# A change to a kernel

A Trainium2 kernel in Tile. Each change is traced through the code before it is run; then its result is given, and at the end why.

## The inputs

From the reference program:

~~~python
D_MODEL = 1024
BATCH = 1
SEQ = 512
DEPTH = 1
HEAD_DIM = 64
N_HEADS = D_MODEL // HEAD_DIM
DIL_HEADS = N_HEADS // 2
SB_HEADS = N_HEADS - DIL_HEADS
DIL_WIDTH = DIL_HEADS * HEAD_DIM
SB_WIDTH = SB_HEADS * HEAD_DIM
QKV_WIDTH = 3 * DIL_WIDTH + 3 * SB_WIDTH
DILATED_BRANCHES = ((128, 1), (512, 4), (2048, 16))
ROPE_DIM = HEAD_DIM // 4
ROPE_THETA = 500000.0
Q_BLOCK = 128
PEER_HEADS = 8
N_SUBKEYS = 128
N_EXPERTS = N_SUBKEYS * N_SUBKEYS
PEER_KEY_DIM = 256
PEER_TOPK = 16
TOKEN_BLOCK = 128
LN_EPS = 1e-5
DEEPNORM_ALPHA = (2.0 * DEPTH) ** 0.25
DEEPNORM_BETA = (8.0 * DEPTH) ** -0.25
kernel_name = "hybrid_dilated_stickbreak_peer_deepnorm"
_drawn_inputs = setup_inputs
def setup_inputs(seed: int = 0) -> dict:
    key = jax.random.key(seed)
    ks = jax.random.split(key, 12)
    f32 = jnp.float32
    x = jax.random.normal(ks[0], (BATCH, SEQ, D_MODEL), f32)
    col_scale = jnp.concatenate([
        jnp.ones((2 * DIL_WIDTH,), f32), jnp.full((DIL_WIDTH,), DEEPNORM_BETA, f32),
        jnp.ones((2 * SB_WIDTH,), f32), jnp.full((SB_WIDTH,), DEEPNORM_BETA, f32)])
    w_in = jax.random.normal(ks[1], (DEPTH, D_MODEL, QKV_WIDTH), f32) * (D_MODEL ** -0.5) * col_scale
    w_out = jax.random.normal(ks[2], (DEPTH, D_MODEL, D_MODEL), f32) * (D_MODEL ** -0.5) * DEEPNORM_BETA
    ln1_g = 1.0 + 0.02 * jax.random.normal(ks[3], (DEPTH, D_MODEL), f32)
    ln1_b = 0.02 * jax.random.normal(ks[4], (DEPTH, D_MODEL), f32)
    peer_wq = jax.random.normal(ks[5], (DEPTH, D_MODEL, PEER_HEADS * PEER_KEY_DIM), f32) * (D_MODEL ** -0.5)
    peer_sub_keys = jax.random.normal(ks[6], (DEPTH, PEER_HEADS, 2, N_SUBKEYS, PEER_KEY_DIM // 2), f32) \
        * ((PEER_KEY_DIM // 2) ** -0.5)
    peer_u = jax.random.normal(ks[7], (DEPTH, N_EXPERTS, D_MODEL), f32) * (D_MODEL ** -0.5)
    peer_v = jax.random.normal(ks[8], (DEPTH, N_EXPERTS, D_MODEL), f32) * DEEPNORM_BETA * (PEER_HEADS ** -0.5)
    ln2_g = 1.0 + 0.02 * jax.random.normal(ks[9], (DEPTH, D_MODEL), f32)
    ln2_b = 0.02 * jax.random.normal(ks[10], (DEPTH, D_MODEL), f32)
    return {"x": x, "w_in": w_in, "w_out": w_out, "ln1_g": ln1_g, "ln1_b": ln1_b,
            "peer_wq": peer_wq, "peer_sub_keys": peer_sub_keys, "peer_u": peer_u,
            "peer_v": peer_v, "ln2_g": ln2_g, "ln2_b": ln2_b}
def setup_inputs(seed=0):
    import zlib
    import numpy as np
    out = dict(_drawn_inputs(seed))
    spreads = {}
    factors = {}
    for name, (base, spread) in spreads.items():
        noise = np.random.default_rng([zlib.crc32(name.encode()), seed]).standard_normal(out[name].shape)
        drawn = base * np.exp(spread * noise) if base else spread * noise
        out[name] = __import__('jax').numpy.asarray(drawn.astype(out[name].dtype))
    for name, factor in factors.items():
        out[name] = (out[name] * factor).astype(out[name].dtype)
    return out
~~~

## The kernel

This version passes the check below.

~~~python
from contextlib import ExitStack
from itertools import cycle
import numpy as np
import concourse.bass as bass
import concourse.tile as tile
from concourse import mybir
from concourse._compat import with_exitstack
F32 = mybir.dt.float32
F32R = mybir.dt.float32r
BF16 = mybir.dt.bfloat16
I32 = mybir.dt.int32
U32 = mybir.dt.uint32
AF = mybir.ActivationFunctionType
OP = mybir.AluOpType
AX = mybir.AxisListType
PSUM = bass.MemoryType.PSUM
P = 128
S = 512
D = 1024
KD = D // P
NT = S // P
HD = 64
NH = 8
PH = 8
TOPK = 16
NSEL = PH * TOPK
ALPHA = float(np.float32(2.0 ** 0.25))
EPS = 1e-5
NEG = -1.0e30
FMIN = -3.0e38
CUTS = [16, 8, 5, 4, 3, 2, 2, 2] + [1] * 8
OFFS = [sum(CUTS[:i]) for i in range(16)]
NCAND = sum(CUTS)
def make_consts():
    half = 8
    inv_freq = (np.float32(500000.0) ** (-np.arange(half, dtype=np.float32) * np.float32(2.0) / np.float32(16))).astype(np.float32)
    ang = np.arange(S, dtype=np.float32)[:, None] * inv_freq[None, :]
    c, s_ = np.cos(ang), np.sin(ang)
    cs = np.concatenate([c, c, -s_, s_], axis=1).astype(np.float32)
    cs = np.ascontiguousarray(cs.reshape(NT, P, 32).transpose(1, 0, 2))
    t = np.arange(P)[:, None]
    s = np.arange(P)[None, :]
    blocks = []
    for delta in range(NT - 1, -1, -1):
        d = delta * P + t - s
        mult = ((d >= 0) & (d <= 128)).astype(np.float64) + ((d >= 0) & (d % 4 == 0)) + ((d >= 0) & (d % 16 == 0))
        with np.errstate(divide="ignore"):
            blocks.append(np.where(mult > 0, -np.log(mult), -NEG))
    mask_a = np.concatenate(blocks, axis=1).astype(np.float32)
    mask_b = np.where(t < s, 0.0, NEG).astype(np.float32)
    tri = np.where(t >= s, -1.0, 0.0).astype(np.float32)
    offs = np.array(OFFS, np.float32)
    doff = np.diff(np.array([0] + OFFS, np.float32))
    iota = np.arange(16, dtype=np.float32)
    small = np.concatenate([offs, doff, iota, np.arange(P, dtype=np.float32)])
    small = np.ascontiguousarray(np.broadcast_to(small[None, :], (P, 48 + P)).astype(np.float32))
    return {"c_cs": cs, "c_maska": mask_a, "c_maskb": mask_b, "c_tri": tri, "c_small": small,
            "c_ident": np.eye(P, dtype=np.float32)}
PARTS = (0,), (1, 2, 3)
SPAN = slice(0, P), slice(P, S)
ND = S - 2 * P
GRP = 16
NG32 = ND // GRP
CG = 8
TG = 4
LEAD = 32
KT = 6
MIXB = (2, 1, 2)
PRE0 = 40
HSTEP = 3
GSTEP = 24
GBUF = 3
GB1, GB2 = 5, 4
NG = 4 * P
GEND = P - 8
WBUF = 4
GST = 64
MAGIC = 12582912.0
PRE = 2 * P - 8
@with_exitstack
def build(ctx, nc, tc, a):
    def open_pool(stack, name, side, bufs=1, space=None):
        kw = {"space": space} if space is not None else {}
        return stack.enter_context(tc.tile_pool(name=name, bufs=bufs, side=side, **kw))
    const = open_pool(ctx, "const", "left")
    keep = open_pool(ctx, "keep", "left")
    ps_h = open_pool(ctx, "ps_h", "left", 2, PSUM)
    front = ctx.enter_context(ExitStack())
    ps_f = open_pool(front, "ps_f", "right", 1, PSUM)
    gat = open_pool(ctx, "gat", "right")
    rqs = ExitStack()
    rp = open_pool(rqs, "rp", "right")
    xsp = open_pool(rqs, "xsp", "right")
    wsp = open_pool(rqs, "wsp", "right")
    rq = open_pool(rqs, "rq", "right")
    wst = open_pool(ctx, "wst", "left", 2)
    qs = ExitStack()
    qkv = open_pool(qs, "qkv", "left")
    work = open_pool(qs, "work", "left", 2)
    qws = ExitStack()
    qw = open_pool(qws, "qw", "left")
    def high(pool, src, shape, nm, bufs=2):
        hi = pool.tile(shape, F32R, name=nm + "h", bufs=bufs)
        lo = pool.tile(shape, F32R, name=nm + "l", bufs=bufs)
        nc.scalar.activation(hi, src, AF.Copy)
        return hi, lo
    def low(src, parts):
        nc.vector.tensor_sub(parts[1], src, parts[0].bitcast(F32))
    def mm3(ps, ah, al, bh, bl, first, last, **kw):
        nc.tensor.matmul(ps, ah, bh, start=first, stop=False, **kw)
        nc.tensor.matmul(ps, ah, bl, start=False, stop=False, **kw)
        nc.tensor.matmul(ps, al, bh, start=False, stop=last, **kw)
    def wload(src, shape):
        w = wst.tile(shape, F32, name="w", bufs=WBUF)
        nc.sync.dma_start(w, src)
        parts = high(wsp, w, shape, "w")
        low(w, parts)
        return parts
    def bank(nm):
        return (ps_h if nm == "h" else ps_f).tile([P, 512], F32, name=nm, bufs={"h": 2, "mm": 3}.get(nm, 1))
    def half_stats(r, st, i):
        nc.vector.bn_stats(st[:, i], r[:, i * 512:(i + 1) * 512])
    def stats_tile():
        return keep.tile([P, 2, 6], F32, name="st", bufs=4)
    def stats(st):
        mv = keep.tile([P, 2], F32, name="mv", bufs=2)
        nc.vector.bn_aggr(mv, st.rearrange("p a b -> p (a b)"))
        w = keep.tile([P, 4], F32, name="lw", bufs=2)
        nc.vector.tensor_scalar_add(w[:, 0:1], mv[:, 1:2], EPS)
        nc.scalar.activation(w[:, 1:2], w[:, 0:1], AF.Ln)
        nc.scalar.activation(w[:, 2:3], w[:, 1:2], AF.Exp, scale=-0.5)
        nc.vector.tensor_mul(w[:, 3:4], w[:, 2:3], w[:, 2:3])
        nc.vector.tensor_mul(w[:, 3:4], w[:, 3:4], w[:, 0:1])
        nc.vector.tensor_scalar(w[:, 3:4], w[:, 3:4], -0.5, 1.5, op0=OP.mult, op1=OP.add)
        nc.vector.tensor_mul(w[:, 2:3], w[:, 2:3], w[:, 3:4])
        return mv, w[:, 2:3]
    def transpose4(src):
        tr = bank("tr").rearrange("p (j t) -> p j t", j=4)
        for j in range(4):
            nc.tensor.transpose(tr[:, j], src[:, j * P:(j + 1) * P], ident)
        return tr
    nc.scalar.preload_act_table_set("natural_log_exp_and_others")
    ones = const.tile([P, 1], F32, name="ones")
    nc.vector.memset(ones, 1.0)
    x2 = keep.tile([P, NT, D], F32, name="x2")
    gate0 = keep.tile([P, NSEL], F32, name="gate0")
    eidx = keep.tile([P, NSEL], I32, name="eidx")
    hg = keep.tile([P, NSEL], F32, name="hg")
    gate1 = keep.tile([P, NSEL], F32, name="gate1")
    eidx1 = keep.tile([P, NSEL], I32, name="eidx1")
    hg1 = keep.tile([P, NSEL], F32, name="hg1")
    gd = tc.dram_tile([P, P // CG, NG32 - 1, CG, GRP], F32, name="gd")
    xh = xsp.tile([P, KD, S], F32R, name="x2h")
    xl = xsp.tile([P, KD, S], F32R, name="x2l")
    x0f = xsp.tile([P, KD, P], F32, name="x0f")
    kA = qkv.tile([P, 4, S], F32, name="kA")
    kB = qkv.tile([P, 4, S], F32, name="kB")
    qA, qB = {}, {}
    v = qkv.tile([P, NT, D], F32, name="v")
    ident = const.tile([P, P], F32, name="c_ident")
    cs = const.tile([P, NT, 32], F32, name="c_cs")
    small = const.tile([P, 48 + P], F32, name="c_small")
    iota = small[:, 48:]
    def xs(tb, k):
        sl = slice(tb * P, (tb + 1) * P)
        return xh[:, k, sl], xl[:, k, sl]
    def xm(pair, k):
        return xh[:, k, SPAN[pair]], xl[:, k, SPAN[pair]]
    def um(ps, n):
        return ps.rearrange("p (b t) -> p b t", b=n)
    def load_x(pair, k):
        t = qw.tile([P, 3 * P], F32, name="xt", bufs=2)[:, :P * len(PARTS[pair])]
        nc.sync.dma_start(t, a["xT"][:, k, SPAN[pair]])
        return t
    def split_x(pair, k, t):
        h, l = xm(pair, k)
        nc.scalar.activation(h, t, AF.Copy)
        nc.vector.tensor_sub(l, t, h.bitcast(F32))
    def rotary(q, tb):
        c_ = cs[:, tb, None, :]
        t1 = qw.tile([P, NH, 16], F32, name="t1")
        t2 = qw.tile([P, NH, 16], F32, name="t2")
        nc.vector.tensor_mul(t1, q[:, :, 0:16], c_[:, :, 0:16].to_broadcast([P, NH, 16]))
        nc.vector.tensor_mul(t2[:, :, 0:8], q[:, :, 8:16], c_[:, :, 16:24].to_broadcast([P, NH, 8]))
        nc.vector.tensor_mul(t2[:, :, 8:16], q[:, :, 0:8], c_[:, :, 24:32].to_broadcast([P, NH, 8]))
        nc.vector.tensor_add(q[:, :, 0:16], t1, t2)
    def turn(q, dst):
        tr = bank("tr").rearrange("p (j t) -> p j t", j=4)
        for j in range(4):
            nc.tensor.transpose(tr[:, j], q[:, 2 * j:2 * j + 2].rearrange("p h d -> p (h d)"), ident)
        nc.scalar.activation(dst, tr, AF.Copy)
    def project_in(pair):
        tbs = PARTS[pair]
        n = len(tbs)
        for g, (kind, dst, scale) in enumerate((("rot", kA, 1.0), ("tok", 0, 1.0), ("rot", qA, -0.125), ("t", kB, 1.0),
                                                ("tok", 512, 1.0), ("t", qB, 0.125))):
            if isinstance(dst, dict):
                dst[pair] = qkv.tile([P, 4, n * P], F32, name=f"q{'AB'[dst is qB]}{pair}")
                dst = dst[pair]
            elif kind != "tok":
                dst = dst[:, :, SPAN[pair]]
            pst = None if kind == "t" and pair else [bank("mm") for _ in range(n)]
            wd, kn = (256, 4) if kind == "t" else (512, 2)
            for i in range(4):
                ch, kq = (i // 2, i % 2) if kind == "t" else (0, i)
                src = a["w_in"][g, i].rearrange("p (k c) -> p k c", k=kn)
                if g == 0:
                    w = wst.tile([P, 2, 512], F32, name="w", bufs=WBUF)
                    wh, wl = (wsp.tile([P, 2, 512], F32R, name=n_, bufs=2) for n_ in ("wh", "wl"))
                    xt = []
                    for k in range(2):
                        (nc.scalar if pair == 0 else nc.sync).dma_start(w[:, k], src[:, k])
                        xt.append(load_x(pair, 2 * kq + k))
                    for k in range(2):
                        nc.scalar.activation(wh[:, k], w[:, k], AF.Copy)
                        split_x(pair, 2 * kq + k, xt[k])
                        low(w[:, k], (wh[:, k], wl[:, k]))
                else:
                    wh, wl = wload(src, [P, kn, wd])
                if kind == "t" and pair and kq == 0:
                    pst = [bank("mm") for _ in range(2)]
                for k in range(kn):
                    kk = kn * kq + k
                    if kind == "t" and pair:
                        for j in range(2):
                            sl = slice(j * P, (j + 1) * P)
                            mm3(pst[j][:, :n * P], wh[:, k, sl], wl[:, k, sl], *xm(pair, kk), kk == 0, kk == KD - 1)
                    else:
                        for t in range(n):
                            mm3(pst[t][:, ch * wd:(ch + 1) * wd], *xs(tbs[t], kk), wh[:, k], wl[:, k], kk == 0, kk == KD - 1)
                if kind == "t" and pair and kq == 1:
                    for j in range(2):
                        nc.scalar.activation(dst[:, 2 * ch + j], pst[j][:, :n * P], AF.Copy, scale=scale)
                yield
            if pair == 0 and g == 0:
                for t, n_ in ((ident, "c_ident"), (cs, "c_cs"), (small, "c_small")):
                    nc.gpsimd.dma_start(t, a[n_])
            if kind == "tok":
                for t in range(n):
                    nc.scalar.activation(v[:, tbs[t], dst:dst + 512], pst[t], AF.Copy)
            elif kind == "rot" or pair == 0:
                for t in range(n):
                    q = qw.tile([P, NH, HD], F32, name="q", bufs=2)
                    nc.scalar.activation(q.rearrange("p h d -> p (h d)"), pst[t], AF.Copy, scale=scale)
                    if kind == "rot":
                        rotary(q, tbs[t])
                    turn(q, dst[:, :, t * P:(t + 1) * P])
    def heads_a(tb, done):
        n = (tb + 1) * P
        nm = work.tile([P, NH], F32, name="nm", bufs=3)
        z = work.tile([P, NH], F32, name="z", bufs=3)
        rz = work.tile([P, NH], F32, name="rz", bufs=3)
        po = bank("h")
        for h in range(NH):
            rows = slice((h % 2) * 64, (h % 2) * 64 + 64)
            ps = bank(next(tags))
            nc.tensor.matmul(ps[:, :n], qA[tb > 0][rows, h // 2, max(tb - 1, 0) * P:max(tb, 1) * P], kA[rows, h // 2, :n], start=True, stop=True)
            s_ = work.tile([P, 512], F32, name="su", bufs=4)
            nc.vector.tensor_tensor_reduce(s_[:, :n], ps[:, :n], maska[:, (3 - tb) * P:], 1.0, 3.0e38,
                                           op0=OP.add, op1=OP.min, accum_out=nm[:, h:h + 1])
            nc.scalar.activation(s_[:, :n], s_[:, :n], AF.Exp, bias=nm[:, h:h + 1], scale=-1.0, accum_out=z[:, h:h + 1])
            tr = ps.rearrange("p (b t) -> p b t", b=4)
            for kb in range(tb + 1):
                nc.tensor.transpose(tr[:, kb], s_[:, kb * P:(kb + 1) * P], ident)
            pT = s_.rearrange("p (b t) -> p b t", b=4)
            nc.scalar.activation(pT[:, :tb + 1], tr[:, :tb + 1], AF.Copy)
            for kb in range(tb + 1):
                nc.tensor.matmul(po[:, h * HD:(h + 1) * HD], pT[:, kb], v[:, kb, h * HD:(h + 1) * HD], start=kb == 0, stop=kb == tb)
            yield
        o = work.tile([P, 512], F32, name="o", bufs=3)
        nc.vector.reciprocal(rz, z)
        nc.vector.tensor_mul(o.rearrange("p (h d) -> p h d", h=NH), po.rearrange("p (h d) -> p h d", h=NH), rz[:, :, None].to_broadcast([P, NH, HD]))
        done.append((o, tb, 0))
    def heads_b(tb, done):
        n = (tb + 1) * P
        po = bank("h")
        for h in range(NH):
            rows = slice((h % 2) * 64, (h % 2) * 64 + 64)
            ps = bank(next(tags)).rearrange("p (b t) -> p b t", b=4)
            for kb in range(tb + 1):
                nc.tensor.matmul(ps[:, kb], kB[rows, h // 2, kb * P:(kb + 1) * P], qB[tb > 0][rows, h // 2, max(tb - 1, 0) * P:max(tb, 1) * P],
                                 start=kb == 0, stop=False, skip_group_check=True)
            nc.tensor.matmul(ps[:, tb], identb, maskb, start=False, stop=True, skip_group_check=True)
            zf = ps.rearrange("p b t -> p (b t)")[:, :n]
            u = work.tile([P, 512], F32, name="su", bufs=4)
            nc.scalar.activation(u[:, :n], zf, AF.Abs)
            nc.scalar.activation(u[:, :n], u[:, :n], AF.Exp, scale=-1.0)
            nc.scalar.activation(u[:, :n], u[:, :n], AF.Ln, bias=ones)
            nc.vector.scalar_tensor_tensor(u[:, :n], zf, 0.0, u[:, :n], op0=OP.max, op1=OP.add)
            nc.tensor.matmul(zf, tri, u[:, :n], start=False, stop=tb == 0, skip_group_check=True)
            for j in range(1, tb + 1):
                nc.tensor.matmul(zf[:, :n - j * P], mones, u[:, j * P:n], start=False, stop=j == tb, skip_group_check=True)
            at = u.rearrange("p (b t) -> p b t", b=4)
            nc.scalar.activation(u[:, :n], zf, AF.Exp)
            for kb in range(tb + 1):
                nc.tensor.matmul(po[:, h * HD:(h + 1) * HD], at[:, kb], v[:, kb, 512 + h * HD:512 + (h + 1) * HD], start=kb == 0, stop=kb == tb)
            yield
        o = work.tile([P, 512], F32, name="o", bufs=3)
        nc.scalar.activation(o, po, AF.Copy)
        done.append((o, tb, 4))
    def xcol(tb, ks):
        return x1[:, ks] if tb == 1 else xf[:, ks, (tb - 2) * P:(tb - 1) * P]
    def place(done):
        for o, tb, k0 in done:
            tr = transpose4(o)
            if tb:
                nc.scalar.activation(xcol(tb, slice(k0, k0 + 4)), tr, AF.Copy)
                continue
            nc.scalar.activation(x0(slice(k0, k0 + 4)), tr, AF.Copy)
        done.clear()
    def attend_a(tb):
        done = []
        yield from heads_a(tb, done)
        place(done)
    def attend_b(tb):
        done = []
        yield from heads_b(tb, done)
        place(done)
    def x0(ks):
        return x0f[:, ks]
    def until(main, side, ratio):
        n = 0
        for _ in main:
            n += 1
            while n >= ratio:
                n -= ratio
                next(side, None)
    def chain(*steps):
        for s_ in steps:
            yield from s_
    def run(*steps):
        ratio = steps[-1] if isinstance(steps[-1], tuple) else (1,) * len(steps)
        for _ in mix(*steps[:len(ratio)], ratio):
            pass
    def mix(*steps):
        ratio = steps[-1]
        live = [(s_, r) for s_, r in zip(steps, ratio)]
        while live:
            for s_, r in list(live):
                for _ in range(r):
                    if next(s_, s_) is s_:
                        live.remove((s_, r))
                        break
                    yield
    def head(steps, n):
        for _ in range(n):
            if next(steps, steps) is steps:
                return
            yield
    sts = {}
    top, topi = {}, {}
    def add_out(tb, c, ps):
        sl = slice(c * 512, (c + 1) * 512)
        nc.vector.scalar_tensor_tensor(x2[:, tb, sl], x2[:, tb, sl], ALPHA, ps, op0=OP.mult, op1=OP.add)
        if c == 0:
            sts[tb] = stats_tile()
        half_stats(x2[:, tb], sts[tb], c)
    def wraw(src, shape):
        w = wst.tile(shape, F32, name="w", bufs=WBUF)
        nc.sync.dma_start(w, src)
        return w
    def project_first():
        for c in range(2):
            ps = bank("h")
            for kq in range(4):
                w = wraw(a["w_out"][c, kq], [P, 2, 512])
                for k in range(2):
                    kk = 2 * kq + k
                    nc.tensor.matmul(ps, x0(kk), w[:, k], start=kk == 0, stop=kk == KD - 1)
                yield
            add_out(0, c, ps)
    wo, ln1 = {}, []
    def project_out(tb, tag):
        for c in range(2):
            ps = bank(tag)
            for kq in range(4):
                if tb == 1:
                    wo[c, kq] = wop.tile([P, 2, 512], F32, name=f"wo{c}{kq}")
                    nc.sync.dma_start(wo[c, kq], a["w_out"][c, kq])
                for k in range(2):
                    kk = 2 * kq + k
                    nc.tensor.matmul(ps, xcol(tb, kk), wo[c, kq][:, k], start=kk == 0, stop=kk == KD - 1)
                yield
            add_out(tb, c, ps)
    def normalize(tb):
        t = [] if tb == 0 else ln1
        if not t:
            for n in ("ln1_g", "ln1_b"):
                t.append(wst.tile([P, D], F32, name="w", bufs=WBUF) if tb == 0 else wop.tile([P, D], F32, name=n))
                nc.sync.dma_start(t[-1], a[n].to_broadcast([P, D]))
        r = x2[:, tb]
        mv, rs = stats(sts[tb])
        nc.vector.scalar_tensor_tensor(r, r, mv[:, 0:1], t[0], op0=OP.subtract, op1=OP.mult)
        nc.vector.scalar_tensor_tensor(r, r, rs, t[1], op0=OP.mult, op1=OP.add)
        yield
        for g in range(2):
            tr = transpose4(r[:, g * 512:(g + 1) * 512])
            ks = slice(4 * g, 4 * g + 4)
            if tb:
                nc.scalar.activation(xcol(tb, ks), tr, AF.Copy)
            else:
                nc.scalar.activation(x0(ks), tr, AF.Copy)
        yield
    def topk16(tb, i, sc):
        s2 = rq.tile([P, P], F32, name="s2", bufs=3)
        nc.vector.max(top[tb][:, i, 0:8], sc)
        nc.vector.max_index(topi[tb][:, i, 0:8], top[tb][:, i, 0:8], sc)
        nc.vector.match_replace(s2, top[tb][:, i, 0:8], sc, FMIN)
        nc.vector.max(top[tb][:, i, 8:16], s2)
        nc.vector.max_index(topi[tb][:, i, 8:16], top[tb][:, i, 8:16], s2)
    def keys(c):
        skT = wst.tile([P, 2, P], F32, name="skT", bufs=2)
        nc.sync.dma_start(skT, a["skT"][:, 2 * c:2 * c + 2])
        return skT
    def tops(tbs):
        for tb in tbs:
            p = r1 if tb == 1 else rp
            top[tb] = p.tile([P, 16, 16], F32, name=f"top{tb}")
            topi[tb] = p.tile([P, 16, 16], U32, name=f"topi{tb}")
    def query_first():
        tops((0,))
        ws = [wraw(a["peer_wq"][:, 0, kh], [P, 4, 256]) for kh in range(2)]
        for c in range(8):
            skT = keys(c)
            sc = rq.tile([P, 3, P], F32, name="sc", bufs=2)
            for j in range(2):
                sl = slice(j * P, (j + 1) * P)
                ps = bank("h")[:, :P]
                for kk in range(KD):
                    nc.tensor.matmul(ps, ws[kk // 4][:, kk % 4, sl], x0(kk), start=kk == 0, stop=kk == KD - 1)
                qT = rq.tile([P, 3 * P], F32, name="qT", bufs=2)[:, :P]
                nc.scalar.activation(qT, ps, AF.Copy)
                psc = bank("ab"[j])[:, :P]
                nc.tensor.matmul(psc, qT, skT[:, j], start=True, stop=True)
                nc.scalar.activation(sc[:, j], psc, AF.Copy)
            if c < 7:
                ws = [wraw(a["peer_wq"][:, c + 1, kh], [P, 4, 256]) for kh in range(2)]
            for j in range(2):
                topk16(0, 2 * c + j, sc[:, j])
            yield
    def query_rest():
        tbs = PARTS[1]
        n = len(tbs) * P
        tops(tbs)
        def raw(c):
            ws = []
            for kh in range(2):
                ws.append(wq.tile([P, 4, 256], F32, name="wq", bufs=4))
                nc.sync.dma_start(ws[-1], a["peer_wq"][:, c, kh])
            return ws
        ws = raw(0)
        for c in range(8):
            nxt = raw(c + 1) if c < 7 else None
            skT = keys(c)
            for j in range(2):
                sl = slice(j * P, (j + 1) * P)
                ps = bank("ab"[j])[:, :n]
                for kk in range(KD):
                    for cols, x_ in ((slice(0, P), x1), (slice(P, n), xf)):
                        nc.tensor.matmul(ps[:, cols], ws[kk // 4][:, kk % 4, sl], x_[:, kk], start=kk == 0 and x_ is x1, stop=kk == KD - 1, skip_group_check=True)
                qT = rq.tile([P, 3 * P], F32, name="qT", bufs=2)
                nc.scalar.activation(qT, ps, AF.Copy)
                psc = bank("mm")[:, :n]
                for t in range(len(tbs)):
                    sl = slice(t * P, (t + 1) * P)
                    nc.tensor.matmul(psc[:, sl], qT[:, sl], skT[:, j], start=True, stop=True)
                sc = rq.tile([P, 3, P], F32, name="sc", bufs=2)
                nc.scalar.activation(sc.rearrange("p t n -> p (t n)"), psc, AF.Copy)
                for t, tb in enumerate(tbs):
                    topk16(tb, 2 * c + j, sc[:, t])
                yield
            ws = nxt
    def route_steps(tb):
        tv = top[tb].rearrange("p (h c) k -> p h c k", c=2)
        topf = rq.tile([P, 8, 2, 16], F32, name="topf", bufs=1)
        nc.vector.tensor_copy(topf.rearrange("p h c k -> p (h c k)"), topi[tb].rearrange("p i k -> p (i k)"))
        topb = rq.tile([P, PH, 16], BF16, name="topb", bufs=1)
        nc.vector.tensor_copy(topb, topf[:, :, 1])
        cand = rq.tile([P, PH, NCAND], F32, name="cand", bufs=1)
        for i in range(8):
            c = CUTS[i]
            nc.vector.tensor_add(cand[:, :, OFFS[i]:OFFS[i] + c], tv[:, :, 1, 0:c], tv[:, :, 0, i:i + 1].to_broadcast([P, PH, c]))
        nc.vector.tensor_add(cand[:, :, OFFS[8]:NCAND], tv[:, :, 0, 8:16], tv[:, :, 1, 0:1].to_broadcast([P, PH, 8]))
        yield
        best = rq.tile([P, PH, 16], F32, name="best", bufs=1)
        posu = rq.tile([P, PH, 16], U32, name="posu", bufs=1)
        for h in range(PH):
            c2 = rq.tile([P, NCAND], F32, name="c2", bufs=2)
            nc.vector.max(best[:, h, 0:8], cand[:, h])
            nc.vector.max_index(posu[:, h, 0:8], best[:, h, 0:8], cand[:, h])
            nc.vector.match_replace(c2, best[:, h, 0:8], cand[:, h], FMIN)
            nc.vector.max(best[:, h, 8:16], c2)
            nc.vector.max_index(posu[:, h, 8:16], best[:, h, 8:16], c2)
            yield
        gt_ = (gate0, gate1)[tb].rearrange("p (h k) -> p h k", h=PH) if tb < 2 else rq.tile([P, PH, 16], F32, name="gate", bufs=1)
        nc.vector.tensor_sub(gt_, best, best[:, :, 0:1].to_broadcast([P, PH, 16]))
        nc.scalar.activation(gt_, gt_, AF.Exp)
        pos = rq.tile([P, NSEL], F32, name="pos", bufs=1)
        nc.vector.tensor_copy(pos, posu.rearrange("p h k -> p (h k)"))
        t64 = rq.tile([P, PH, 16], F32, name="t64", bufs=1)
        nc.vector.tensor_scalar_mul(t64, topf[:, :, 0], 64.0)
        d0 = rq.tile([P, PH, 16], F32, name="d0", bufs=1)
        nc.vector.tensor_copy(d0[:, :, 0:1], t64[:, :, 0:1])
        nc.vector.tensor_sub(d0[:, :, 1:16], t64[:, :, 1:16], t64[:, :, 0:15])
        nc.vector.tensor_add(d0, d0, small[:, None, 16:32].to_broadcast([P, PH, 16]))
        H2, HS = PH // 2, NSEL // 2
        yield
        big = [P, H2, 16, 16]
        i1 = rq.tile([P, NSEL], F32, name="i1", bufs=1)
        i2 = rq.tile([P, NSEL], F32, name="i2", bufs=1)
        bo = rq.tile([P, NSEL], F32, name="bo", bufs=1)
        for e in range(2):
            sl = slice(e * HS, (e + 1) * HS)
            ge = wst.tile([P, HS, 16], F32, name="w", bufs=WBUF)
            gev = ge.rearrange("p (h k) j -> p h k j", h=H2)
            nc.vector.tensor_tensor(ge, pos[:, sl, None].to_broadcast([P, HS, 16]), small[:, None, 0:16].to_broadcast([P, HS, 16]), op=OP.is_ge)
            yield
            nc.vector.tensor_mul(gev, gev, d0[:, e * H2:(e + 1) * H2, None, :].to_broadcast(big))
            yield
            nc.vector.reduce_sum(bo[:, sl], ge, axis=AX.X)
            yield
        gz = rq.tile([P, PH], F32, name="gz", bufs=1)
        nc.vector.reduce_sum(gz, gt_, axis=AX.X)
        nc.vector.reciprocal(gz, gz)
        nc.vector.tensor_mul(gt_, gt_, gz[:, :, None].to_broadcast([P, PH, 16]))
        nc.vector.tensor_sub(bo, bo, pos)
        nc.vector.tensor_scalar(i1, bo, 1.0 / 64.0, MAGIC, op0=OP.mult, op1=OP.add)
        nc.vector.tensor_scalar(i1, i1, MAGIC, None, op0=OP.subtract)
        nc.vector.scalar_tensor_tensor(bo, i1, 64.0, bo, op0=OP.mult, op1=OP.subtract)
        for e in range(2):
            sl = slice(e * HS, (e + 1) * HS)
            eq = rq.tile([P, HS, 16], BF16, name="eq", bufs=1)
            nc.vector.tensor_tensor(eq, bo[:, sl, None].to_broadcast([P, HS, 16]), small[:, None, 32:48].to_broadcast([P, HS, 16]), op=OP.is_equal)
            yield
            eqv = eq.rearrange("p (h k) j -> p h k j", h=H2)
            nc.vector.tensor_mul(eqv, eqv, topb[:, e * H2:(e + 1) * H2, None, :].to_broadcast(big))
            yield
            for w_ in (8, 4, 2):
                nc.vector.tensor_add(eq[:, :, :w_], eq[:, :, :w_], eq[:, :, w_:2 * w_])
            nc.vector.tensor_add(i2[:, sl], eq[:, :, 0], eq[:, :, 1])
            yield
        if tb < 2:
            nc.vector.scalar_tensor_tensor((eidx, eidx1)[tb], i1, float(P), i2, op0=OP.mult, op1=OP.add)
            return
        tr = bank("tr").rearrange("p (j t) -> p j t", j=4)
        for j, s_ in enumerate((i1, i2, gt_.rearrange("p h k -> p (h k)"))):
            nc.tensor.transpose(tr[:, j], s_, ident)
        s1 = rp.tile([P, P], BF16, name="s1", bufs=2)
        sg = rp.tile([P, 2, P], F32, name="sg", bufs=2)
        nc.scalar.activation(s1, tr[:, 0], AF.Copy)
        nc.scalar.activation(sg, tr[:, 1:3], AF.Copy)
        gate[tb] = s1, sg
        yield
    def load_x2():
        for tb in range(NT):
            for _ in range(4):
                yield
            nc.sync.dma_start(x2[:, tb], a["x"][tb * P:(tb + 1) * P])
    gus = {}
    yg = []
    g2 = []
    sets = (eidx, gate0, hg), (eidx1, gate1, hg1)
    def gather(n):
        tb, kind, j = n // (2 * P), n // P % 2, n % P
        u = gat.tile([P, D], F32, name="g", bufs=GB1) if not g2 or n % (GB1 + GB2) < GB1 else g2[0].tile([P, D], F32, name="g2", bufs=GB2)
        nc.gpsimd.indirect_dma_start(out=u, out_offset=None, in_=a["peer_v" if kind else "peer_u"],
                                     in_offset=bass.IndirectOffsetOnAxis(ap=sets[tb][0][:, j:j + 1], axis=0))
        return u
    def gather_use(n, u):
        tb, kind, j = n // (2 * P), n // P % 2, n % P
        _, gate_, hs = sets[tb]
        x = x2[:, tb]
        if kind == 0:
            nc.vector.scalar_tensor_tensor(u, u, 1.0, x, op0=OP.mult, op1=OP.mult, accum_out=hs[:, j:j + 1])
            if j == P - 1:
                nc.scalar.activation(hs, hs, AF.Gelu)
                nc.vector.tensor_mul(hs, hs, gate_)
                nc.vector.tensor_scalar_mul(x, x, ALPHA)
        elif j == 1:
            nc.vector.tensor_scalar_mul(yg[0], u, hs[:, j:j + 1])
        else:
            acc = (x, yg[0])[j % 2]
            nc.vector.scalar_tensor_tensor(acc, u, hs[:, j:j + 1], acc, op0=OP.mult, op1=OP.add)
        if kind and j == P - 1:
            nc.vector.tensor_add(x, x, yg[0])
    done = issued = 0
    limit = 0
    def gathers(n):
        nonlocal done, issued
        while done < n:
            ahead_ = GB1 + GB2 if g2 else GB1
            while issued < min(done + ahead_ - 1, limit):
                gus[issued] = gather(issued)
                issued += 1
            gather_use(done, gus.pop(done))
            done += 1
            yield
    run(project_in(0), load_x2())
    def wcl(name, shape):
        t = work.tile(shape, F32, name=name, bufs=1)
        nc.gpsimd.dma_start(t, a[name])
        return t
    maska = wcl("c_maska", [P, NT * P])
    tri = wcl("c_tri", [P, P])
    maskbf = work.tile([P, 512], F32, name="su", bufs=4)[:, :P]
    nc.gpsimd.dma_start(maskbf, a["c_maskb"])
    identb = work.tile([P, P], BF16, name="identb", bufs=1)
    nc.vector.tensor_copy(identb, ident)
    maskb = work.tile([P, P], BF16, name="maskb", bufs=1)
    nc.vector.tensor_copy(maskb, maskbf)
    mones = work.tile([P, P], F32, name="mones", bufs=1)
    nc.vector.memset(mones, -1.0)
    us, usp, gls, vs, vsp, acts, gts, gate = {}, {}, {}, {}, {}, {}, {}, {}
    steps = [(tb, t) for tb in (2, 3) for t in range(0, P, TG)]
    NS = len(steps)
    hot1, hot, hot2, gps, stages = {}, {}, {}, {}, {}
    def one_hot_b(s):
        if s < NS:
            tb, t = steps[s]
            hot1[s] = gb.tile([P, P, TG], BF16, name="o1b", bufs=GBUF)
            nc.vector.tensor_tensor(hot1[s], gate[tb][0][:, None, t:t + TG].to_broadcast([P, P, TG]), iob, op=OP.is_equal)
    def one_hot_2(s):
        if s < NS:
            tb, t = steps[s]
            hot2[s] = gb.tile([P, TG, P], F32, name="o2")
            nc.vector.tensor_tensor(hot2[s], gate[tb][1][:, 0, t:t + TG, None].to_broadcast([P, TG, P]),
                                    iota[:, None, :].to_broadcast([P, TG, P]), op=OP.is_equal)
    def gated(s):
        if s < NS:
            tb, t = steps[s]
            o1b = hot1.pop(s)
            hot[s] = gb.tile([P, TG, P], F32, name="o1", bufs=GBUF)
            for j in range(TG):
                nc.scalar.activation(hot[s][:, j], o1b[:, :, j], AF.Copy, scale=gate[tb][1][:, 1, t + j:t + j + 1])
    def g_mm(s):
        o1, o2 = hot.pop(s), hot2.pop(s)
        gps[s] = bank(("a", "b", "mm", "mm", "mm")[s % 5])
        for j in range(TG):
            nc.tensor.matmul(gps[s][:, j * P:(j + 1) * P], o2[:, j], o1[:, j], start=True, stop=True)
    def g_out(s):
        gi, t0 = s * TG // GRP, s * TG % GRP
        if t0 == 0:
            stages[0] = gb.tile([P, P, GRP], F32, name="stage") if gi < NG32 - 1 else glast
        nc.scalar.activation(stages[0][:, :, t0:t0 + TG], gps.pop(s).rearrange("p (j i) -> p i j", j=TG), AF.Copy)
        if t0 + TG == GRP and gi < NG32 - 1:
            for i in range(0, P, GST):
                nc.sync.dma_start(gd[:, i // CG:(i + GST) // CG, gi], stages[0][:, i:i + GST].rearrange("p (g c) t -> p g c t", c=CG))
    def load_u(c):
        if c < P:
            us[c] = wst.tile([P, KD, P], F32, name="w", bufs=WBUF)
            nc.sync.dma_start(us[c], a["uT"][c])
    def gelu(c, ps):
        if c % 2 == 0:
            gls[c // 2] = up.tile([P, 2, ND], F32, name="gl", bufs=LEAD // 2 + 2)
        nc.scalar.activation(gls[c // 2][:, c % 2], ps[:, :ND], AF.Gelu)
    hps = {}
    def h_part(c, k0, k1):
        if k0 == 0:
            hps[c] = ps_h.tile([P, 512], F32, name="h", bufs=2)
        for k in range(k0, k1):
            nc.tensor.matmul(hps[c][:, :ND], us[c][:, k], xf[:, k], start=k == 0, stop=k == KD - 1)
        if k1 == KD:
            del us[c]
    def h_mm(c):
        if c < P:
            h_part(c, 0, KD)
            gelu(c, hps.pop(c))
    ahead = iter([(c, k) for c in range(LEAD) for k in range(KD)])
    def run_ahead(n):
        out = None
        for _ in range(n):
            nxt_ = next(ahead, None)
            if nxt_ is None:
                break
            c, k = nxt_
            if c == k == 0:
                for i in range(3):
                    load_u(i)
            if k == 0:
                load_u(c + 3)
                if c and c - 1 in hps:
                    out = c - 1
            h_part(c, k, k + 1)
        if out is not None:
            gelu(out, hps.pop(out))
    def whole_ahead():
        for _ in range(2):
            run_ahead(KD)
            yield
    tags = cycle("ab")
    proj = project_in(1)
    run(attend_a(0))
    until(attend_b(0), proj, 4)
    run(project_first())
    until(normalize(0), proj, 1)
    until(query_first(), proj, 8)
    until(route_steps(0), proj, 3)
    rest = []
    limit = PRE0
    run(gathers(PRE0), proj, chain(*(heads_a(tb, rest) for tb in (1, 2, 3))), MIXB)
    qws.close()
    rqs.close()
    xf = open_pool(ctx, "xfp", "right").tile([P, KD, 2 * P], F32, name="xf")
    g2.append(open_pool(ctx, "g2", "right"))
    yg.append(g2[0].tile([P, D], F32, name="yg"))
    r1 = open_pool(ctx, "r1", "right")
    rp = open_pool(rqs, "rp", "right")
    wqs = ExitStack()
    x1 = open_pool(wqs, "x1p", "right").tile([P, KD, P], F32, name="x1")
    wos = ExitStack()
    wop = open_pool(wos, "wop", "right")
    limit = 2 * P
    gs = gathers(2 * P)
    place(rest)
    tags = cycle(("a", "b", "mm", "mm"))
    run(attend_b(1), head(gs, 24), (1, 3))
    run(attend_b(2), chain(project_out(1, "mm"), normalize(1)), head(gs, 28), (1, 1, 3))
    run(attend_b(3), chain(project_out(2, "mm"), normalize(2)), head(gs, 28), (1, 1, 3))
    run(project_out(3, "mm"), head(gs, 16), (1, 2))
    run(normalize(3))
    qs.close()
    wos.close()
    up = open_pool(ctx, "up", "left")
    rq = open_pool(wqs, "rq", "right")
    wq = open_pool(wqs, "wq", "right")
    until(query_rest(), mix(whole_ahead(), head(gs, 40), (1, 8)), 0.5)
    wqs.close()
    glast = open_pool(ctx, "gls", "left").tile([P, P, GRP], F32, name="glast")
    gtp = open_pool(ctx, "gtp", "left", 2)
    rq = open_pool(rqs, "rq", "right")
    gb = open_pool(rqs, "gb", "right", 2)
    iob = gb.tile([P, P, TG], BF16, name="iob", bufs=1)
    nc.vector.tensor_copy(iob, iota[:, :, None].to_broadcast([P, P, TG]))
    def load_g(c):
        if c < P and c % CG == 0:
            gts[c // CG] = gtp.tile([P, NG32 - 1, CG, GRP], F32, name="gt")
            nc.sync.dma_start(gts[c // CG], gd[:, c // CG])
    def load_v(c):
        if c >= P:
            return
        vs[c] = vp.tile([P, D], F32, name="v", bufs=4)
        nc.sync.dma_start(vs[c], a["peer_v"][c * P:(c + 1) * P])
    with tc.manual_schedule():
        for i, _ in enumerate(route_steps(2)):
            if i % 3 == 0:
                run_ahead(KD)
        one_hot_b(0)
        one_hot_b(1)
        gated(0)
        one_hot_2(0)
        third = route_steps(3)
        for s in range(NS):
            one_hot_b(s + 2)
            gated(s + 1)
            one_hot_2(s + 1)
            if next(third, third) is third or s > NS - GSTEP:
                for _ in head(gs, 1):
                    pass
            g_mm(s)
            if s:
                g_out(s - 1)
            run_ahead(HSTEP - (s % 4 == 3))
        g_out(NS - 1)
        rqs.close()
        vp = open_pool(ctx, "vp", "left", 2)
        rq = open_pool(ctx, "rq", "right")
        for n in range(4):
            load_v(n)
        load_g(0)
        def split_v(c, part=3):
            if c < P:
                if part & 1:
                    k = c % 3 if c >= P - 9 else 0
                    if k:
                        pool, nm, n = ((gat, "g", GB1), (g2[0], "g2", GB2))[k - 1]
                        vsp[c] = [pool.tile([P, D], F32R, name=nm, bufs=n) for _ in range(2)]
                    else:
                        vsp[c] = [vp.tile([P, D], F32R, name="v" + s_, bufs=3) for s_ in "hl"]
                    nc.scalar.activation(vsp[c][0], vs[c], AF.Copy)
                if part & 2:
                    low(vs.pop(c), vsp[c])
        for c, k in ahead:
            if k == 0:
                load_u(c + 3)
            h_part(c, k, KD)
            if c - 1 in hps:
                gelu(c - 1, hps.pop(c - 1))
            for _ in range(KD - 1 - k):
                next(ahead)
            for _ in head(gs, 3):
                pass
        gelu(LEAD - 1, hps.pop(LEAD - 1))
        split_v(0)
        front.close()
        ps_y = open_pool(ctx, "ps_y", "right", 1, PSUM)
        yps = [[ps_y.tile([P, 512], F32, name=f"y{t}{h}") for h in range(2)] for t in range(2)]
        def act_prep(c, n, part=3):
            if part & 1:
                gl = gls[c // 2][:, c % 2:c % 2 + n]
                g4 = gl.rearrange("p n (a b) -> p n a b", b=GRP)
                nc.vector.tensor_mul(g4[:, :, :-1], g4[:, :, :-1], gts[c // CG][:, :, c % CG:c % CG + n].rearrange("p a n b -> p n a b"))
                nc.vector.tensor_mul(gl[:, :, ND - GRP:], gl[:, :, ND - GRP:], glast[:, c:c + n])
                if n == 1:
                    hl = up.tile([P, 1, 2 * ND], F32R, name="gl", bufs=LEAD // 2 + 2)
                else:
                    hl = vp.tile([P, 2, 2 * ND], F32R, name="a", bufs=2)
                nc.scalar.activation(hl[:, :, :ND], gl, AF.Copy)
                for i in range(n):
                    acts[c + i] = hl[:, i]
                pre_a[c] = hl, gl
            if part & 2:
                hl, gl = pre_a.pop(c)
                nc.vector.tensor_sub(hl[:, :, ND:], gl, hl[:, :, :ND].bitcast(F32))
        def y_mm(t, c, halves=(0, 1)):
            ah, al = (acts[c][:, b_ + t * P:b_ + (t + 1) * P] for b_ in (0, ND))
            vh, vl = vsp[c]
            terms = (ah, vh), (ah, vl), (al, vh)
            for n, (s_, w_) in enumerate(terms):
                for hf in halves:
                    nc.tensor.matmul(yps[t][hf], s_, w_[:, hf * 512:(hf + 1) * 512],
                                     start=c == 0 and n == 0, stop=c == P - 1 and n == len(terms) - 1)
        def final(tb):
            sls = [slice(hf * 512, (hf + 1) * 512) for hf in range(2)]
            st = stats_tile()
            if tb < 2:
                y = x2[:, tb]
                for hf in range(2):
                    half_stats(y, st, hf)
                yield
            else:
                y = wst.tile([P, D], F32, name="w", bufs=WBUF)
                for hf, sl in enumerate(sls):
                    nc.vector.scalar_tensor_tensor(y[:, sl], x2[:, tb, sl], ALPHA, yps[tb - 2][hf], op0=OP.mult, op1=OP.add)
                    half_stats(y, st, hf)
                    yield
            mv, rs = stats(st)
            yield
            for sl in sls:
                nc.vector.scalar_tensor_tensor(y[:, sl], y[:, sl], mv[:, 0:1], ln2[0][:, sl], op0=OP.subtract, op1=OP.mult)
                nc.vector.scalar_tensor_tensor(y[:, sl], y[:, sl], rs, ln2[1][:, sl], op0=OP.mult, op1=OP.add)
                (nc.gpsimd if tb < 2 else nc.sync).dma_start(a["out"][tb * P:(tb + 1) * P, sl], y[:, sl])
                yield
        pre_a = {}
        act_prep(0, 2)
        late = route_steps(1)
        todo2 = iter(())
        def spent(b, e):
            return 0.16 * (e - b) + 0.84 * max(0, min(e, P - LEAD) - b)
        pre = done
        nxt = {"v": 1, "a": 2, "l": 4}
        def upto(kind, last, use):
            now = list(range(nxt[kind], min(last, P - 1) + 1))
            nxt[kind] += len(now)
            for c in now:
                use(c)
            return now
        def upto_a(last):
            now = []
            while nxt["a"] <= min(last, P - 1):
                c = nxt["a"]
                n = 2 if c < P - 12 else 1
                nxt["a"] += n
                act_prep(c, n, 1)
                now.append((c, n))
            return now
        def split_all(c):
            ext = max(0, c - (P - 11))
            nv = upto("v", min(c + 5, c + 1 + (c > P - LEAD) + ext), lambda k: split_v(k, 1))
            na = upto_a(c + 1 + max(0, ext - 1))
            for k in nv:
                split_v(k, 2)
            for k in na:
                act_prep(*k, 2)
        for c in range(P - KT):
            split_all(c)
            goal = min(NG, pre - (-(NG - pre) * spent(0, c) // spent(0, GEND)))
            if limit < NG:
                next(late, None)
                if next(late, late) is late:
                    limit = NG
            goal = min(goal, limit)
            if done < goal:
                for _ in gathers(int(goal)):
                    pass
                if done == NG:
                    todo2 = chain(todo2, final(1))
            next(todo2, None)
            h_mm(c + LEAD)
            for t in range(2):
                y_mm(t, c)
            load_u(c + LEAD + 3)
            load_g(c + 4)
            upto("l", nxt["v"] + 2, load_v)
            if c == P - LEAD:
                nc.scalar.preload_act_table_set("natural_log_exp_and_others")
                todo2 = final(0)
                ln2 = []
                for n in ("ln2_g", "ln2_b"):
                    ln2.append(wst.tile([P, D], F32, name="w", bufs=WBUF))
                    nc.sync.dma_start(ln2[-1], a[n].to_broadcast([P, D]))
        upto("l", P, load_v)
        for c in range(P - KT, P):
            split_all(c)
        run(todo2)
        for t in range(2):
            for hfs in ((0, 1),) if t == 0 else ((0,), (1,)):
                for c in range(P - KT, P):
                    y_mm(t, c, hfs)
            run(final(t + 2))
def by_tile(w, g):
    if g in (3, 4):
        return w.reshape(2, 4, P, 2, 256).transpose(3, 0, 2, 1, 4).reshape(4, P, 1024)
    return w.reshape(4, 2, P, 512).transpose(0, 2, 1, 3).reshape(4, P, 1024)
def layout(inputs):
    f = {k: np.asarray(v) for k, v in inputs.items()}
    x = f["x"].reshape(S, D)
    arr = {
        "x": x,
        "xT": x.T.reshape(KD, P, S).transpose(1, 0, 2),
        "w_in": np.stack([by_tile(f["w_in"].reshape(D, 6, 512)[:, g], g) for g in (1, 2, 0, 4, 5, 3)]),
        "w_out": f["w_out"].reshape(4, 2, P, 2, 512).transpose(3, 0, 2, 1, 4),
        "peer_wq": f["peer_wq"].reshape(2, 4, P, 8, 256).transpose(2, 3, 0, 1, 4),
        "skT": f["peer_sub_keys"].reshape(16, P, P).transpose(2, 0, 1),
        "peer_u": f["peer_u"].reshape(P * P, D),
        "peer_v": f["peer_v"].reshape(P * P, D),
        "uT": f["peer_u"].reshape(P, P, KD, P).transpose(0, 3, 2, 1),
    }
    for n in ("ln1_g", "ln1_b", "ln2_g", "ln2_b"):
        arr[n] = f[n].reshape(1, D)
    arr.update(make_consts())
    return {k: np.ascontiguousarray(v) for k, v in arr.items()}
def kernel(**inputs):
    import concourse.bacc as bacc
    from concourse.bass_utils import run_bass_kernel_spmd
    nc = bacc.Bacc("TRN2", target_bir_lowering=False, num_devices=1)
    arrays = layout(inputs)
    aps = {n: nc.dram_tensor(n, v.shape, mybir.dt.from_np(v.dtype), kind="ExternalInput").ap() for n, v in arrays.items()}
    aps["out"] = nc.dram_tensor("out", (S, D), F32, kind="ExternalOutput").ap()
    with tile.TileContext(nc) as tc:
        build(nc, tc, aps)
    r = run_bass_kernel_spmd(nc, [arrays], core_ids=[0])
    return r.results[0]["out"].reshape(1, S, D)
~~~

## The check

Each version is built for the chip and then run in the instruction-level simulator with its race detector on. The run must end, and the outputs must be finite and agree with the reference within bounds. A version can fail by a data race, a semaphore race, a deadlock, NaN or inf, wrong values, a read of memory that it has not written, or a refusal by the build. The simulator fills memory that was never written with NaN and refuses most reads of bytes that still belong to an earlier tile. Tile gives a tile its slot at its first write; tiles of one tag take their slots in the order in which the code first writes them, while other ready work may be reordered; a deadlock over slots is found when the kernel is built.

## Change 1, to the kernel above

~~~diff
--- before.py
+++ after.py
@@ -63,7 +63,7 @@
 NG32 = ND // GRP
 CG = 8
 TG = 4
-LEAD = 32
+LEAD = 28
 KT = 6
 MIXB = (2, 1, 2)
 PRE0 = 40
@@ -511,7 +511,7 @@
         bo = rq.tile([P, NSEL], F32, name="bo", bufs=1)
         for e in range(2):
             sl = slice(e * HS, (e + 1) * HS)
-            ge = wst.tile([P, HS, 16], F32, name="w", bufs=WBUF)
+            ge = (rq if tb else wst).tile([P, HS, 16], F32, name="w", bufs=1 if tb else WBUF)
             gev = ge.rearrange("p (h k) j -> p h k j", h=H2)
             nc.vector.tensor_tensor(ge, pos[:, sl, None].to_broadcast([P, HS, 16]), small[:, None, 0:16].to_broadcast([P, HS, 16]), op=OP.is_ge)
             yield
@@ -640,7 +640,7 @@
     def g_out(s):
         gi, t0 = s * TG // GRP, s * TG % GRP
         if t0 == 0:
-            stages[0] = gb.tile([P, P, GRP], F32, name="stage") if gi < NG32 - 1 else glast
+            stages[0] = stg.tile([P, P, GRP], F32, name="stage") if gi < NG32 - 1 else glast
         nc.scalar.activation(stages[0][:, :, t0:t0 + TG], gps.pop(s).rearrange("p (j i) -> p i j", j=TG), AF.Copy)
         if t0 + TG == GRP and gi < NG32 - 1:
             for i in range(0, P, GST):
@@ -723,10 +723,11 @@
     up = open_pool(ctx, "up", "left")
     rq = open_pool(wqs, "rq", "right")
     wq = open_pool(wqs, "wq", "right")
-    until(query_rest(), mix(whole_ahead(), head(gs, 40), (1, 8)), 0.5)
+    until(query_rest(), mix(whole_ahead(), head(gs, 46), (1, 10)), 0.4)
     wqs.close()
     glast = open_pool(ctx, "gls", "left").tile([P, P, GRP], F32, name="glast")
     gtp = open_pool(ctx, "gtp", "left", 2)
+    stg = open_pool(rqs, "stg", "right", 2)
     rq = open_pool(rqs, "rq", "right")
     gb = open_pool(rqs, "gb", "right", 2)
     iob = gb.tile([P, P, TG], BF16, name="iob", bufs=1)
@@ -759,14 +760,15 @@
             g_mm(s)
             if s:
                 g_out(s - 1)
-            run_ahead(HSTEP - (s % 4 == 3))
+            run_ahead(HSTEP - (s % 2))
         g_out(NS - 1)
         rqs.close()
         vp = open_pool(ctx, "vp", "left", 2)
         rq = open_pool(ctx, "rq", "right")
-        for n in range(4):
+        load_v(0)
+        load_g(0)
+        for n in range(1, 4):
             load_v(n)
-        load_g(0)
         def split_v(c, part=3):
             if c < P:
                 if part & 1:
@@ -790,6 +792,9 @@
             for _ in head(gs, 3):
                 pass
         gelu(LEAD - 1, hps.pop(LEAD - 1))
+        late = route_steps(1)
+        for _ in head(late, 15):
+            pass
         split_v(0)
         front.close()
         ps_y = open_pool(ctx, "ps_y", "right", 1, PSUM)
@@ -800,19 +805,20 @@
                 g4 = gl.rearrange("p n (a b) -> p n a b", b=GRP)
                 nc.vector.tensor_mul(g4[:, :, :-1], g4[:, :, :-1], gts[c // CG][:, :, c % CG:c % CG + n].rearrange("p a n b -> p n a b"))
                 nc.vector.tensor_mul(gl[:, :, ND - GRP:], gl[:, :, ND - GRP:], glast[:, c:c + n])
-                if n == 1:
-                    hl = up.tile([P, 1, 2 * ND], F32R, name="gl", bufs=LEAD // 2 + 2)
+                if c >= P - 12:
+                    ah, al = (up.tile([P, 2, ND], F32R, name="gl", bufs=LEAD // 2 + 2) for _ in range(2))
                 else:
                     hl = vp.tile([P, 2, 2 * ND], F32R, name="a", bufs=2)
-                nc.scalar.activation(hl[:, :, :ND], gl, AF.Copy)
+                    ah, al = hl[:, :, :ND], hl[:, :, ND:]
+                nc.scalar.activation(ah, gl, AF.Copy)
                 for i in range(n):
-                    acts[c + i] = hl[:, i]
-                pre_a[c] = hl, gl
+                    acts[c + i] = ah[:, i], al[:, i]
+                pre_a[c] = ah, al, gl
             if part & 2:
-                hl, gl = pre_a.pop(c)
-                nc.vector.tensor_sub(hl[:, :, ND:], gl, hl[:, :, :ND].bitcast(F32))
+                ah, al, gl = pre_a.pop(c)
+                nc.vector.tensor_sub(al, gl, ah.bitcast(F32))
         def y_mm(t, c, halves=(0, 1)):
-            ah, al = (acts[c][:, b_ + t * P:b_ + (t + 1) * P] for b_ in (0, ND))
+            ah, al = (x_[:, t * P:(t + 1) * P] for x_ in acts[c])
             vh, vl = vsp[c]
             terms = (ah, vh), (ah, vl), (al, vh)
             for n, (s_, w_) in enumerate(terms):
@@ -842,7 +848,6 @@
                 yield
         pre_a = {}
         act_prep(0, 2)
-        late = route_steps(1)
         todo2 = iter(())
         def spent(b, e):
             return 0.16 * (e - b) + 0.84 * max(0, min(e, P - LEAD) - b)
@@ -858,7 +863,7 @@
             now = []
             while nxt["a"] <= min(last, P - 1):
                 c = nxt["a"]
-                n = 2 if c < P - 12 else 1
+                n = 2
                 nxt["a"] += n
                 act_prep(c, n, 1)
                 now.append((c, n))
~~~

### Trace

1. Hunks in order:
- `LEAD` goes 32 to 28. It sets the `ahead` length, the tag `gl` bufs (18 to 16), `h_mm(c + LEAD)`, `load_u(c + LEAD + 3)`, `spent` and the `c == P - LEAD` branch.
- `ge` comes from `rq` (tag `w`, bufs 1) for tb 1 to 3, and from `wst` for tb 0.
- `stage` moves from `gb` to a new pool `stg`, opened in `rqs` before `rq`.
- The `until(query_rest(), ...)` pacing changes.
- `run_ahead(HSTEP - (s % 2))` replaces `s % 4 == 3`.
- `load_g(0)` moves ahead of `load_v(1..3)`.
- `late` is created earlier and advanced 15 steps.
- `act_prep` for c >= 116 works in pairs, with `ah` and `al` as two `gl` tiles; `acts` holds tuples.

2. Does `ahead` still get drained? It has 28*8 = 224 items. `whole_ahead` takes 16. `route_steps(2)` yields 1+8+1+6+6+1 = 23 times, so i = 0,3,..,21 gives 8 calls of 8 = 64. The 64 main steps take 3 or 2 each, 160 in all. The supply is 240, so the last 16 requests meet `if nxt_ is None: break`. With the old constants it was 16+64+176 = 256, exactly 32*8. At c=27, k=0, `load_u(30)` runs and `out = 26` is gelu'd at the end of that call. `hps[27]` stays until `gelu(LEAD - 1, hps.pop(LEAD - 1))`. The loop `for c, k in ahead` is empty, so it skips nothing.

3. Handover to the main loop: `us` then holds 28, 29, 30. Trip c=0 runs `h_mm(28)` and `load_u(31)`; a middle trip c=50 runs 78 and loads 81; c=99 runs 127. At most four `w` tiles are live. At c=100, `h_mm(128)` and `load_u(131)` are skipped by `c < P`, and `ln2` takes two slots of four. `final(2)` and `final(3)` take the other two. Nothing waits for a slot that cannot free.

4. Are 16 `gl` slots enough? The ahead phase fills pairs 0 to 13. At c=0 pair 14 is written; at c=2 pair 15. Pair 0 was consumed by `act_prep(0, 2)` before the loop and pair 1 at c=1. In general, trip c (even) writes pair c/2+14, whose sixteenth predecessor c/2-2 was prepared at an earlier trip. The supply holds.

5. The tail of the same tag: pairs 58 to 63 need 12 extra tiles. `split_all` prepares 116 at c=115 and 118 at c=117. At c=118 last is 119 and nxt is 120, so nothing. Then 120 at c=119, 122 at c=120, 124 at c=121, 126 at c=122. At c=115 the live set is gl 58..63 plus two, 8 tiles. At c=122, `y_mm` has passed 121, leaving gl 63 plus hi/lo for 122, 124 and 126: 7. Even if slots rotated strictly, tile 75 would follow tile 59, which was freed at c=117. No cycle over slots appears.

6. Shapes and indices: `ah` is [P,2,256] F32R, `gl` a [P,2,256] slice, and `acts[c + i] = ah[:, i], al[:, i]` gives [P,256]. `y_mm` slices `t * P:(t + 1) * P` for t=0,1, in range. In the other branch `ah, al = hl[:, :, :ND], hl[:, :, ND:]` name the same bytes as before. Part 2 writes `al` before any `y_mm` of that c, since `split_all` ends with it. Pair 126 covers 126 and 127, and `gts[15]` arrives through `load_g(120)` at c=116, ahead of c=119.

7. Space: `ge` is 64*16*4 = 4096 bytes in `rq`. Tag `gl` loses 2*2*256*4 = 4096. `stage` (2*8192) only changes pool within `rqs`. In the one-hot phase and in the last phase the net change is 0 bytes; in the query phase it is -4096, as no route step runs there. The budget that held still holds.

8. `stg` order: the right side opens `rp`, `stg`, `rq`, `gb` in one stack, closed by `rqs.close()` in reverse. `g_out` reads `stg` only after it is bound. The later `rq` overlays those bytes, and Tile orders its first writes behind the stage DMAs, which were issued earlier and depend on nothing later.

9. Early `late`: it reads `top[1]`, `topi[1]` in `r1`, which stays open, and `small`. With tb=1 it touches no PSUM bank, so `front.close()` does not meet it. `rq` is bound before its first step. It has 22 yields; 15 are taken up front, then two per trip: 16-17, 18-19, 20-21, and at c=3 the 22nd and the end. Only then does `limit = NG` apply, after the `eidx1` write. Can a gather with n >= 256 be issued before that? `min(done + ahead_ - 1, limit)` bars it.

10. Gather counts: 40+24+28+28+16 = 136, about 38 in the query phase (40 side steps less two for `whole_ahead`), then s = 23..63 gives 41: pre is about 215, below 256. At c=3 the goal is about 224.

11. The dangerous spot is `split_v` for 119 and up, which takes `g`/`g2` slots while gathers may hold them; `low` sits on VectorE ahead of the `gather_use` that would free a slot. `split_v(119)` runs at c=117 with done = goal(116). `spent(0,116)` = 102.56, `spent(0,120)` = 103.2; 297*102.56/103.2 = 295.2, up to 296, so done = 511 and issued = 512. One gather is live, 511 % 9 = 7, in `g2`; 1+2 tiles fit 4 slots. The conclusion holds for any pre above about 190. At c=118, 121 needs two of five `g` slots, which are free. At c=120 the goal reaches 512, so `final(1)` is chained.

12. `load_g(0)` follows all `gd` writes in code, and the DRAM tile is tracked; the `load_v` tiles behind it have four slots. `final(0)` first runs at c=101, with done well above 256. The Gelu on `hg1` falls near c=59, before the table preload.

13. The riskiest new access is the pair of `gl` tiles for c >= 116 together with the shifted gather pace; `bufs=LEAD // 2 + 2` and done = 511 at c=117 close them. Everything traced points to a version that builds, ends and agrees with the reference. The remaining doubt is a slot or space detail that does not show in the sums.

Verdict before the run: it passes the check (chance of passing: 88 in 100).

### Result

The version passed the check.

## Why change 1 passed

A near version deadlocked:

~~~text
DeadlockException: Deadlock detected!
Tile g_5589 (needed by I-5592, InstDMACopy from kernel.py::566) is waiting for a slot of tag 'g' (without tag= or offset=, a tile's tag is its name) of pool 'gat' (bufs=5); all of that tag's slots are held by g_4590, g_4595, g_4645, g_5542, g_5564.
Tile w_5249 (needed by I-5250, InstTensorTensor from kernel.py::516) is waiting for a slot of tag 'w' (without tag= or offset=, a tile's tag is its name) of pool 'wst' (bufs=4); all of that tag's slots are held by w_4991, w_5069, w_5148, w_5231.
If the tiles on a line above must be live at the same time, raise bufs= for their tag or give some of them another tag.
[cut]
~~~

From that version to this one:

~~~diff
--- before.py
+++ after.py
@@ -64,5 +64,5 @@
 CG = 8
 TG = 4
-LEAD = 34
+LEAD = 28
 KT = 6
 MIXB = (2, 1, 2)
@@ -512,5 +512,5 @@
         for e in range(2):
             sl = slice(e * HS, (e + 1) * HS)
-            ge = wst.tile([P, HS, 16], F32, name="w", bufs=WBUF)
+            ge = (rq if tb else wst).tile([P, HS, 16], F32, name="w", bufs=1 if tb else WBUF)
             gev = ge.rearrange("p (h k) j -> p h k j", h=H2)
             nc.vector.tensor_tensor(ge, pos[:, sl, None].to_broadcast([P, HS, 16]), small[:, None, 0:16].to_broadcast([P, HS, 16]), op=OP.is_ge)
~~~

The tightest place is `ge` inside `route_steps(3)`, interleaved with `run_ahead`. Its first write falls at s=10. By then 16+64+25 = 105 `ahead` items have run, so item (13, 0) is done and `us[13]` to `us[16]` fill all four `w` slots of `wst`.

In the near version `ge` needs a fifth slot. `us[13]` frees only after item 112, but trips 10 and 11 reach 108 and 110. `g_mm(12)` needs `one_hot_2(12)`, which sits behind `ge` on VectorE. So the matmuls that would free `us[13]` never start.

That fits the message: w_5249, needed by InstTensorTensor I-5250, waits while four `w` tiles are held. Likely these are the four `us` tiles; the message does not name them. The `g` wait is likely a consequence, since VectorE also consumes the gathers.

Here `(rq if tb else wst)` gives that `ge` its own slot. The kernel before the change kept `wst`, but `HSTEP - (s % 4 == 3)` protected it: items reach 108, 111, then 113 before `g_mm(12)`. The slower `s % 2` pace removes that margin. `LEAD` does not alter these counts. The deciding rule, slots freed only by later issue, comes from the code and the message.

On a chip. No chip run of this version is shown, and a pass in the simulator leaves that open.

The trace in hindsight. The forecast was right, but no step decided it: the trace never set `ge` against the `us` tiles of the one-hot loop. Step 7 treats `ge` as bytes only, and step 3's "At most four `w` tiles are live" covers the main loop only. Step 13 names the `gl` pair as the riskiest access; the near version's deadlock was over `w`.

Two numbers are false. Step 10 counts 40 side steps in the query phase, but subtracting 0.4 repeatedly in floating point falls just short and gives 39, so 37 gathers run there and pre is 214. Step 11, "At c=120 the goal reaches 512": with pre 214, 298*102.88/103.2 = 297.08, rounded up to 298, so the goal is 512 at c=118. The slot argument stands, because `split_all(118)` runs before that goal. Item, slot and gather counts in the other steps recount correctly. The pass settles the doubts about space and slots.

To carry over. When a change slows matmuls that free slots of a shared tag, count that tag's live tiles at each other user's first write. Then check that the freeing matmuls come, on their own engine, before any instruction that needs one queued behind that write.
